# A change to a kernel

A Trainium2 kernel in Tile. Each change is traced through the code before it is run; then its result is given, and at the end why.

## The inputs

From the reference program:

~~~python
D_MODEL = 1024
BATCH = 1
SEQ = 1024
DEPTH = 2
N_EVEN = (DEPTH + 1) // 2
N_ODD = DEPTH // 2
QBLK = 128
EPS = 1e-6
MASK_VALUE = -1e30
A_WIDTH = D_MODEL // 2
A_HEAD_DIM = 64
A_HEADS = A_WIDTH // (2 * A_HEAD_DIM)
B_WIDTH = D_MODEL - A_WIDTH
POOL_WINDOWS = (2, 4, 8, 16)
B_GROUPS = len(POOL_WINDOWS)
B_GROUP_DIM = B_WIDTH // B_GROUPS
AB_IN = 3 * A_WIDTH + B_WIDTH
C_HEAD_DIM = 64
C_Q_HEADS = D_MODEL // C_HEAD_DIM
C_KV_HEADS = 2
C_GROUP = C_Q_HEADS // C_KV_HEADS
C_WINDOW = 128
C_IN = (C_Q_HEADS + 2 * C_KV_HEADS) * C_HEAD_DIM
D_FF = 2816
CONV_W = 3
kernel_name = "hybrid_diffattn_pool_swa_sink_convffn"
_drawn_inputs = setup_inputs
def setup_inputs(seed: int = 0) -> dict:
    key = jax.random.key(seed)
    ks = jax.random.split(key, 24)
    f32 = jnp.float32
    nrm = lambda k, shape, s: jax.random.normal(k, shape, f32) * s
    return {
        "x": nrm(ks[0], (BATCH, SEQ, D_MODEL), 1.0),
        "ab_norm": 1.0 + nrm(ks[1], (N_EVEN, D_MODEL), 0.02),
        "ab_w_in": nrm(ks[2], (N_EVEN, D_MODEL, AB_IN), D_MODEL ** -0.5),
        "a_q_norm": 1.0 + nrm(ks[3], (N_EVEN, A_HEAD_DIM), 0.02),
        "a_k_norm": 1.0 + nrm(ks[4], (N_EVEN, A_HEAD_DIM), 0.02),
        "a_lambda": nrm(ks[5], (N_EVEN, 4, A_HEAD_DIM), 0.1),
        "a_sub_norm": 1.0 + nrm(ks[6], (N_EVEN, 2 * A_HEAD_DIM), 0.02),
        "b_w_group": nrm(ks[7], (N_EVEN, B_GROUPS, B_GROUP_DIM, B_GROUP_DIM), B_GROUP_DIM ** -0.5),
        "b_scale": 1.0 + nrm(ks[8], (N_EVEN, B_WIDTH), 0.1),
        "ab_w_out": nrm(ks[9], (N_EVEN, A_WIDTH + B_WIDTH, D_MODEL), (A_WIDTH + B_WIDTH) ** -0.5),
        "c_norm": 1.0 + nrm(ks[10], (N_ODD, D_MODEL), 0.02),
        "c_w_in": nrm(ks[11], (N_ODD, D_MODEL, C_IN), D_MODEL ** -0.5),
        "c_q_norm": 1.0 + nrm(ks[12], (N_ODD, C_HEAD_DIM), 0.02),
        "c_k_norm": 1.0 + nrm(ks[13], (N_ODD, C_HEAD_DIM), 0.02),
        "c_sinks": nrm(ks[14], (N_ODD, C_Q_HEADS), 0.5),
        "c_w_out": nrm(ks[15], (N_ODD, C_Q_HEADS * C_HEAD_DIM, D_MODEL), (C_Q_HEADS * C_HEAD_DIM) ** -0.5),
        "f_norm": 1.0 + nrm(ks[16], (DEPTH, D_MODEL), 0.02),
        "f_w_up": nrm(ks[17], (DEPTH, D_MODEL, 2 * D_FF), D_MODEL ** -0.5),
        "f_conv": nrm(ks[18], (DEPTH, CONV_W, 2 * D_FF), CONV_W ** -0.5),
        "f_conv_b": nrm(ks[19], (DEPTH, 2 * D_FF), 0.02),
        "f_w_down": nrm(ks[20], (DEPTH, D_FF, D_MODEL), D_FF ** -0.5),
    }
def setup_inputs(seed=0):
    import zlib
    import numpy as np
    out = dict(_drawn_inputs(seed))
    spreads = {}
    factors = {'a_q_norm': 5.07,
     'a_k_norm': 6.421,
     'a_sub_norm': 5.006,
     'c_norm': 8.0,
     'c_q_norm': 8.0,
     'c_k_norm': 8.0,
     'f_norm': 3.395,
     'f_conv_b': 3.419,
     'c_sinks': 64.0}
    for name, (base, spread) in spreads.items():
        noise = np.random.default_rng([zlib.crc32(name.encode()), seed]).standard_normal(out[name].shape)
        drawn = base * np.exp(spread * noise) if base else spread * noise
        out[name] = __import__('jax').numpy.asarray(drawn.astype(out[name].dtype))
    for name, factor in factors.items():
        out[name] = (out[name] * factor).astype(out[name].dtype)
    return out
~~~

## The kernel

This version passes the check below.

~~~python
import math
from contextlib import ExitStack
import numpy as np
import concourse.bacc as _bacc
import concourse.bass as bass
import concourse.tile as tile
from concourse import mybir
from concourse.bass_utils import run_bass_kernel_spmd as _run
from concourse._compat import with_exitstack
F32 = mybir.dt.float32
F32R = mybir.dt.float32r
I32 = mybir.dt.int32
AF = mybir.ActivationFunctionType
ALU = mybir.AluOpType
AX = mybir.AxisListType
P = 128
D = 1024
S = 1024
ND = D // P
NB = S // P
HALF = 512
NF = 22
EPS = 1e-6
BIG = 1e30
AH = 4
LAM_INIT = 0.8 - 0.6 * math.exp(-0.3 * 0)
WINDOWS = (2, 4, 8, 16)
NG = 4
PAR_NORM = 0
PAR_AQ, PAR_AK, PAR_SUB, PAR_CQ, PAR_CK = 32, 33, 34, 35, 36
PAR_BS = 37
PAR_SINK = 41
PAR_N = 57
class Trunk:
    def __init__(self, ctx, tc, I, out):
        self.tc, self.nc, self.I, self.out = tc, tc.nc, I, out
        mk = lambda name, bufs, **k: ctx.enter_context(tc.tile_pool(name=name, bufs=bufs, **k))
        self.pc = mk("const", 1)
        self.pa = mk("acts", 1)
        self.pw = mk("weights", 1)
        self.pt = mk("small", 4)
        self.ps = mk("psum", 1, space=bass.MemoryType.PSUM)
        self.pd = mk("spill", 1, space=bass.MemoryType.DRAM)
        self.n = 0
    BUFS = {"x": 8, "xg": 16, "g": 9, "t": 5, "wr": 2, "ws": 8}
    def big(self, tag, dt=F32, shape=(P, 1024)):
        self.n += 1
        return self.pa.tile(list(shape), dt, name=f"{tag}_{self.n}", tag=tag, bufs=self.BUFS[tag])
    def half(self, dt=F32, shape=(P, 512)):
        self.n += 1
        return self.pa.tile(list(shape), dt, name=f"hf_{self.n}", tag="hf", bufs=4)
    def small(self, cols, tag, dt=F32, bufs=2):
        self.n += 1
        return self.pt.tile([P, cols], dt, name=f"{tag}_{self.n}", tag=tag, bufs=bufs)
    BANKS = {"s": 3, "q": 3, "d": 2}
    def bank(self, tag="q"):
        self.n += 1
        return self.ps.tile([P, 512], F32, name=f"ps{tag}_{self.n}", tag="ps" + tag, bufs=self.BANKS[tag])
    def mm3(self, out, pairs):
        k = 0
        n = 3 * len(pairs)
        for (ah, al), (bh, bl) in pairs:
            for a, b in ((ah, bh), (ah, bl), (al, bh)):
                self.nc.tensor.matmul(out, a, b, start=(k == 0), stop=(k == n - 1))
                k += 1
    def urgent(self):
        return self.tc.high_priority(offset=4000)
    def split(self, raw, hi, lo, eng=None):
        nc = self.nc
        nc.scalar.activation(hi, raw, AF.Copy)
        (eng or nc.vector).tensor_tensor(out=lo, in0=raw, in1=hi.bitcast(F32), op=ALU.subtract)
    def weave(self, main, side, rate):
        credit = 0.0
        for cost in main:
            credit += cost * rate
            while credit > 0:
                step = next(side, None)
                if step is None:
                    break
                credit -= step
    @staticmethod
    def drain(gen):
        for _ in gen:
            pass
    def load_split(self, src, tag="ws", shape=(P, 1024)):
        nc = self.nc
        raw = self.big("wr", F32, shape)
        nc.sync.dma_start(raw[:], src)
        hi = self.big(tag, F32R, shape)
        lo = self.big(tag, F32R, shape)
        with self.urgent():
            self.split(raw[:], hi[:], lo[:], nc.gpsimd)
        return hi, lo
    def rsqrt(self, out, z, cols):
        nc = self.nc
        seed = self.small(cols, "seed", I32, bufs=1)
        nc.vector.tensor_scalar(seed[:], z.bitcast(I32), -0.5, float(0x5F3759DF), ALU.mult, ALU.add)
        zh = self.small(cols, "zh", bufs=1)
        nc.vector.tensor_scalar(zh[:], z, -0.5, None, ALU.mult)
        y = seed[:].bitcast(F32)
        for it in range(3):
            t = self.small(cols, "nt", bufs=1)
            nc.vector.tensor_tensor(out=t[:], in0=y, in1=y, op=ALU.mult)
            nc.vector.tensor_tensor(out=t[:], in0=t[:], in1=zh[:], op=ALU.mult)
            if it < 2:
                yn = self.small(cols, "ny")
                dst = yn[:]
            else:
                dst = out
            nc.vector.scalar_tensor_tensor(
                out=dst, in0=t[:], scalar=1.5, in1=y, op0=ALU.add, op1=ALU.mult)
            y = dst
    def setup(self):
        nc, I = self.nc, self.I
        c = lambda name, cols, dt=F32: self.pc.tile([P, cols], dt, name=name, tag=name)
        self.par = c("par", PAR_N)
        nc.sync.dma_start(self.par[:], I["params"])
        self.idn = c("idn", P)
        nc.sync.dma_start(self.idn[:], I["ident"])
        self.cnt = c("cnt", 16)
        nc.sync.dma_start(self.cnt[:], I["counts"])
        nc.vector.reciprocal(self.cnt[:], self.cnt[:])
        self.gq = c("gq", 2)
        nc.vector.tensor_scalar(self.gq[:, 0:1], self.par[:, PAR_AQ:PAR_AQ + 1], -0.125, None, ALU.mult)
        nc.vector.tensor_scalar(self.gq[:, 1:2], self.par[:, PAR_CQ:PAR_CQ + 1], -0.125, None, ALU.mult)
        self.subg = c("subg", 1)
        nc.vector.tensor_scalar(
            self.subg[:], self.par[:, PAR_SUB:PAR_SUB + 1], 1.0 - LAM_INIT, None, ALU.mult)
        self.nsink = c("nsink", 16)
        nc.vector.tensor_scalar(
            self.nsink[:], self.par[:, PAR_SINK:PAR_SINK + 16], -1.0, None, ALU.mult)
        lam = self.half()
        nc.sync.dma_start(lam[:, :256], I["lam"])
        lp = lam[:, :256].rearrange("p (a b d) -> p a b d", a=2, b=2)
        pv = lam[:, 256:384].rearrange("p (a d) -> p a d", a=2)
        nc.vector.tensor_tensor(out=pv, in0=lp[:, :, 0, :], in1=lp[:, :, 1, :], op=ALU.mult)
        ls = c("lamsum", 2)
        nc.vector.tensor_reduce(ls[:], pv, axis=AX.X, op=ALU.add)
        le = c("lamexp", 2)
        nc.scalar.activation(le[:], ls[:], AF.Exp)
        self.neglam = c("neglam", 1)
        nc.vector.scalar_tensor_tensor(
            out=self.neglam[:], in0=le[:, 1:2], scalar=LAM_INIT, in1=le[:, 0:1],
            op0=ALU.subtract, op1=ALU.subtract)
    def norm_begin(self, idx):
        self.nidx = idx
        self.nxg = [(self.big("xg", F32R), self.big("xg", F32R)) for _ in range(ND)]
        self.nacc = [None, None]
        self.nr = self.small(NB, "r", bufs=2)
        self.nrbc = self.big("rbc")
    BUFS["rbc"] = 1
    def norm_feed(self, d, h, x):
        nc = self.nc
        sl = slice(h * HALF, (h + 1) * HALF)
        g = self.par[:, PAR_NORM + 8 * self.nidx + d:PAR_NORM + 8 * self.nidx + d + 1]
        hi, lo = self.nxg[d]
        nc.scalar.activation(hi[:, sl], x, AF.Copy, scale=g)
        nc.vector.scalar_tensor_tensor(
            out=lo[:, sl], in0=x, scalar=g, in1=hi[:, sl].bitcast(F32), op0=ALU.mult, op1=ALU.subtract)
        sq = self.half()
        nc.scalar.activation(sq[:], x, AF.Square)
        if d == 0:
            self.nacc[h] = sq
        else:
            acc = self.nacc[h]
            nc.gpsimd.tensor_tensor(out=acc[:], in0=acc[:], in1=sq[:], op=ALU.add)
    def norm_stats(self, h):
        nc = self.nc
        acc = self.nacc[h]
        pt = self.bank()
        for b in range(4):
            nc.tensor.transpose(pt[:, b * P:(b + 1) * P], acc[:, b * P:(b + 1) * P], self.idn[:])
        ms = self.small(4, "ms")
        nc.vector.tensor_reduce(ms[:], pt[:].rearrange("p (b f) -> p b f", b=4), axis=AX.X, op=ALU.add)
        z = self.small(4, "z")
        nc.vector.tensor_scalar(z[:], ms[:], 1.0 / D, EPS, ALU.mult, ALU.add)
        r = self.nr[:, 4 * h:4 * h + 4]
        self.rsqrt(r, z[:], 4)
        pb = self.bank()
        for b in range(4):
            nc.tensor.matmul(
                pb[:, b * P:(b + 1) * P],
                self.nr[:, 4 * h + b:4 * h + b + 1].to_broadcast([P, P]), self.idn[:],
                start=True, stop=True)
        nc.scalar.activation(self.nrbc[:, h * HALF:(h + 1) * HALF], pb[:], AF.Copy)
    def norm_done(self):
        return self.nxg, self.nr, self.nrbc
    def contract(self, ws, gs, x, after=None):
        nc = self.nc
        order = [(d, h) for d in range(ND) for h in range(2)]
        if after is not None:
            order = [(d, h) for h in range(2) for d in range(ND)]
        for d, h in order:
                yield 0.65 * len(ws)
                po = self.bank("dq"[d % 2])
                self.mm3(po[:], [((wh[:, d * P:(d + 1) * P], wl[:, d * P:(d + 1) * P]), g(h))
                                 for (wh, wl), g in zip(ws, gs)])
                xs = x[d][:, h * HALF:(h + 1) * HALF]
                with self.urgent():
                    nc.vector.tensor_tensor(out=xs, in0=po[:], in1=xs, op=ALU.add)
                if after is not None:
                    after(d, h, xs)
                    if d == ND - 1:
                        after(None, h, None)
    def ffn(self, layer, x, norm, after, begin=lambda: None):
        nc, I = self.nc, self.I
        xg, r, rbc = norm
        self.n += 1
        conv = self.pc.tile([P, 8 * NF], F32, name=f"conv_{self.n}", tag="conv", bufs=1)
        nc.sync.dma_start(conv[:], I["conv"][layer])
        def up_weights(i):
            return [self.load_split(I["w_up"][layer, 2 * i + k]) for k in range(2)]
        def convolve(ps, f):
            cw = lambda k: conv[:, 4 * f + k:4 * f + k + 1]
            hr = self.big("t")
            for h in range(2):
                sl = slice(h * HALF, (h + 1) * HALF)
                nc.vector.tensor_tensor(out=hr[:, sl], in0=ps[h][:], in1=rbc[:, sl], op=ALU.mult)
            c = self.big("t")
            nc.scalar.activation(c[:], hr[:], AF.Identity, bias=cw(3), scale=cw(2))
            nc.vector.scalar_tensor_tensor(
                out=c[:, 1:], in0=hr[:, :S - 1], scalar=cw(1), in1=c[:, 1:], op0=ALU.mult, op1=ALU.add)
            nc.vector.scalar_tensor_tensor(
                out=c[:, 2:], in0=hr[:, :S - 2], scalar=cw(0), in1=c[:, 2:], op0=ALU.mult, op1=ALU.add)
            return c
        def up(i, w):
            pss = [[None, None], [None, None]]
            order = [(0, 0), (1, 0), (0, 1), (1, 1)] if i == 0 else [(0, 0), (0, 1), (1, 0), (1, 1)]
            for k, h in order:
                wh, wl = w[k]
                sl = slice(h * HALF, (h + 1) * HALF)
                pss[k][h] = self.bank("s")
                self.mm3(pss[k][h][:], [((wh[:, d * P:(d + 1) * P], wl[:, d * P:(d + 1) * P]),
                                          (xg[d][0][:, sl], xg[d][1][:, sl])) for d in range(ND)])
            cg = convolve(pss[0], 2 * i)
            th = self.big("t")
            nc.scalar.activation(th[:], cg[:], AF.Tanh, scale=0.5)
            nc.vector.scalar_tensor_tensor(
                out=th[:], in0=th[:], scalar=1.0, in1=cg[:], op0=ALU.add, op1=ALU.mult)
            cu = convolve(pss[1], 2 * i + 1)
            nc.vector.scalar_tensor_tensor(
                out=cu[:], in0=th[:], scalar=0.5, in1=cu[:], op0=ALU.mult, op1=ALU.mult)
            gh, gl = self.big("g", F32R), self.big("g", F32R)
            self.split(cu[:], gh[:], gl[:])
            return gh, gl
        def acc(g):
            gh, gl = g
            return lambda h: (gh[:, h * HALF:(h + 1) * HALF], gl[:, h * HALF:(h + 1) * HALF])
        def down_weights(i):
            return [self.load_split(I["w_down"][layer, i + k]) for k in range(2)]
        steps = [("up", 0), ("up", 1)]
        for i in range(0, NF - 4, 2):
            steps += [("up", i + 2), ("down", i), ("up", i + 3)]
        steps += [("up", NF - 2), ("up", NF - 1), ("down", NF - 4), ("down", NF - 2)]
        load = {"up": up_weights, "down": down_weights}
        gs = {}
        w = load["up"](0)
        for n, (kind, i) in enumerate(steps):
            wn = load[steps[n + 1][0]](steps[n + 1][1]) if n + 1 < len(steps) else None
            if kind == "up":
                gs[i] = up(i, w)
            else:
                last = i == NF - 2
                if last:
                    begin()
                self.drain(self.contract(w, [acc(gs[i]), acc(gs[i + 1])], x, after if last else None))
            w = wn
    def in_weights(self, src):
        return [self.load_split(src[k], shape=(P, 4, 256)) for k in range(2)]
    def in_tokens(self, w, xg, b):
        po = self.bank("d")
        out = po[:, 0:256]
        n = 0
        for d in range(ND):
            wh, wl = w[d // 4]
            xh, xl = (t[:, b * P:(b + 1) * P] for t in xg[d])
            for a, m in ((xh, wh), (xh, wl), (xl, wh)):
                self.nc.tensor.matmul(out, a, m[:, d % 4, :], start=(n == 0), stop=(n == 23))
                n += 1
        return out, po[:, 256:]
    def head_stats(self, po, sq, ms, raw):
        nc = self.nc
        with self.urgent():
            nc.scalar.activation(raw, po, AF.Copy)
            nc.scalar.activation(sq, po, AF.Square)
            nc.vector.tensor_reduce(
                ms, sq.rearrange("p (g e) -> p g e", e=64), axis=AX.X, op=ALU.add)
    def head_norm(self, ms, r, k, raws, blocks):
        nc = self.nc
        cols = NB * k
        msv = ms[:].rearrange("p (b k) -> p b k", k=k)
        rb = r[:, :, None].to_broadcast([P, NB, k])
        z = self.small(cols, "hz", bufs=1)
        zv = z[:].rearrange("p (b k) -> p b k", k=k)
        nc.vector.tensor_tensor(out=zv, in0=msv, in1=rb, op=ALU.mult)
        nc.vector.tensor_tensor(out=zv, in0=zv, in1=rb, op=ALU.mult)
        nc.vector.tensor_scalar(z[:], z[:], 1.0 / 64, EPS, ALU.mult, ALU.add)
        R = self.small(cols, "hr", bufs=1)
        self.rsqrt(R[:], z[:], cols)
        Rv = R[:].rearrange("p (b k) -> p b k", k=k)
        nc.vector.tensor_tensor(out=Rv, in0=Rv, in1=rb, op=ALU.mult)
        for i, raw in enumerate(raws):
            v = raw[:].rearrange("p (b k e) -> p b k e", b=blocks, k=k)
            nc.vector.tensor_tensor(
                out=v, in0=v,
                in1=Rv[:, i * blocks:(i + 1) * blocks, :, None].to_broadcast([P, blocks, k, 64]),
                op=ALU.mult)
    def stack_q(self, get, gain, dsts):
        nc = self.nc
        for h in range(2):
            pt = self.bank()
            for b in range(4):
                nc.tensor.transpose(pt[:, b * P:(b + 1) * P], get(4 * h + b), self.idn[:])
            sl = slice(h * HALF, (h + 1) * HALF)
            for m, dst in enumerate(dsts):
                rows, other = slice(m * 64, (m + 1) * 64), slice((1 - m) * 64, (2 - m) * 64)
                nc.scalar.activation(dst[rows, sl], pt[rows, :], AF.Copy, scale=gain[rows, :])
                nc.vector.scalar_tensor_tensor(
                    out=dst[other, sl], in0=pt[rows, :], scalar=gain[rows, :], in1=dst[rows, sl].bitcast(F32),
                    op0=ALU.mult, op1=ALU.subtract)
    def stack_k(self, get, gain, his, lo):
        nc = self.nc
        for h in range(2):
            pt = self.bank()
            for b in range(4):
                nc.tensor.transpose(pt[:, b * P:(b + 1) * P], get(4 * h + b), self.idn[:])
            sl = slice(h * HALF, (h + 1) * HALF)
            for m, hi in enumerate(his):
                rows, other = slice(m * 64, (m + 1) * 64), slice((1 - m) * 64, (2 - m) * 64)
                nc.scalar.activation(hi[rows, sl], pt[rows, :], AF.Copy, scale=gain[rows, :])
                nc.scalar.activation(hi[other, sl], pt[rows, :], AF.Copy, scale=gain[rows, :])
                nc.vector.scalar_tensor_tensor(
                    out=lo[rows, sl], in0=pt[rows, :], scalar=gain[rows, :], in1=hi[rows, sl].bitcast(F32),
                    op0=ALU.mult, op1=ALU.subtract)
    def scores(self, out, m, q, k, qs, ks):
        nc = self.nc
        his, lo = k
        rows = slice(m * 64, (m + 1) * 64)
        nc.tensor.matmul(out, q[:, qs], his[m][:, ks], start=True, stop=False)
        nc.tensor.matmul(out, q[rows, qs], lo[rows, ks], start=False, stop=True)
    def project_qk(self, w, norm, raws):
        xg, r, _ = norm
        raws += [self.big("x"), self.big("x")]
        ms = self.small(NB * 4, "hms", bufs=2)
        for b in range(NB):
            po, sq = self.in_tokens(w, xg, b)
            self.head_stats(po, sq, ms[:, 4 * b:4 * b + 4],
                            raws[b // 4][:, (b % 4) * 256:(b % 4 + 1) * 256])
            if b == NB - 1:
                self.head_norm(ms, r, 4, raws, 4)
            yield 2.6
    def project_v(self, w, norm, raws):
        xg, r, _ = norm
        raws += [self.big("x"), self.big("x")]
        for b in range(NB):
            po, _ = self.in_tokens(w, xg, b)
            with self.urgent():
                self.nc.scalar.activation(
                    raws[b // 4][:, (b % 4) * 256:(b % 4 + 1) * 256], po, AF.Copy, scale=r[:, b:b + 1])
            yield 2.6
    def split_v(self, raws):
        vs = []
        for i in range(4):
            v = self.big("g", F32R, (P, 2, 2, 2, P))
            src = raws[i // 2][:, (i % 2) * 512:(i % 2 + 1) * 512].rearrange("p (b h e) -> p b h e", b=2, h=2)
            for b in range(2):
                hi, lo = v[:, b, :, 0, :], v[:, b, :, 1, :]
                self.split(src[:, b], hi, lo)
            vs.append(v)
        return vs
    def a_attend(self, h, raws, vs, o):
        nc, I = self.nc, self.I
        tab = self.big("t")
        nc.sync.dma_start(tab[:], I["tab_a"][h])
        q = [self.big("g", F32R) for _ in range(2)]
        k = ([self.big("g", F32R) for _ in range(2)], self.big("g", F32R))
        get = lambda o: (lambda b: raws[b // 4][:, (b % 4) * 256 + o:(b % 4) * 256 + o + P])
        self.stack_q(get(0), self.gq[:, 0:1], q)
        self.stack_k(get(P), self.par[:, PAR_AK:PAR_AK + 1], *k)
        yield 8.0
        ms = self.small(NB, "oms")
        r0 = self.small(NB, "r0")
        for j in range(NB):
            n = (j + 1) * P
            l = self.small(2, "l")
            ps = []
            for m in range(2):
                p = self.big("t")
                low = 3e38
                for c in range(0, n, HALF):
                    w = min(HALF, n - c)
                    e = max(w, 256)
                    s = self.bank("s")
                    self.scores(s[:, :e], m, q[m], k, slice(j * P, (j + 1) * P), slice(c, c + e))
                    mn = self.small(1, "mn")
                    nc.vector.tensor_tensor_reduce(
                        out=p[:, c:c + w], in0=s[:, :w], in1=tab[:, S - n + c:S - n + c + w],
                        scale=1.0, scalar=low, op0=ALU.add, op1=ALU.min, accum_out=mn[:])
                    low = mn[:]
                nc.scalar.activation(p[:, :n], p[:, :n], AF.Exp, bias=mn[:], scale=-1.0,
                                     accum_out=l[:, m:m + 1])
                ps.append(p)
                yield 0.3 + 0.14 * (j + 1)
            rl = self.small(2, "rl")
            nc.vector.reciprocal(rl[:], l[:])
            nc.vector.tensor_copy(r0[:, j:j + 1], rl[:, 0:1])
            al = self.small(1, "al")
            nc.vector.scalar_tensor_tensor(
                out=al[:], in0=l[:, 0:1], scalar=self.neglam[:], in1=rl[:, 1:2],
                op0=ALU.mult, op1=ALU.mult)
            at = ps[0]
            nc.vector.scalar_tensor_tensor(
                out=at[:, :n], in0=ps[1][:, :n], scalar=al[:], in1=at[:, :n], op0=ALU.mult, op1=ALU.add)
            po = self.bank()
            for c in range(0, n, HALF):
                w = min(HALF, n - c)
                pt = self.bank()
                for kb in range(w // P):
                    nc.tensor.transpose(
                        pt[:, kb * P:(kb + 1) * P], at[:, c + kb * P:c + (kb + 1) * P], self.idn[:])
                th, tl = self.half(F32R), self.half(F32R)
                self.split(pt[:, :w], th[:, :w], tl[:, :w])
                for kb in range(w // P):
                    b = c // P + kb
                    v = vs[b // 2][:, b % 2, h % 2].rearrange("p t e -> p (t e)")
                    for t, tt in enumerate((th, tl)):
                        nc.tensor.matmul(po[:, :256], tt[:, kb * P:(kb + 1) * P], v,
                                         start=(b == 0 and t == 0), stop=(b == j and t == 1))
            ob = o[:, j * P:(j + 1) * P]
            nc.vector.tensor_reduce(
                ob, po[:, :256].rearrange("p (t e) -> p e t", t=2), axis=AX.X, op=ALU.add)
            nc.scalar.activation(po[:, 256:384], ob, AF.Square, accum_out=ms[:, j:j + 1])
            yield 0.8 + 0.28 * (j + 1)
        z = self.small(NB, "oz")
        nc.vector.tensor_tensor(out=z[:], in0=ms[:], in1=r0[:], op=ALU.mult)
        nc.vector.tensor_tensor(out=z[:], in0=z[:], in1=r0[:], op=ALU.mult)
        nc.vector.tensor_scalar(z[:], z[:], 1.0 / P, EPS, ALU.mult, ALU.add)
        R = self.small(NB, "oR")
        self.rsqrt(R[:], z[:], NB)
        nc.vector.tensor_tensor(out=R[:], in0=R[:], in1=r0[:], op=ALU.mult)
        ov = o[:].rearrange("p (b e) -> p b e", b=NB)
        nc.vector.tensor_tensor(
            out=ov, in0=ov, in1=R[:, :, None].to_broadcast([P, NB, P]), op=ALU.mult)
        for c in range(2):
            pt = self.bank()
            for b in range(4):
                nc.tensor.transpose(pt[:, b * P:(b + 1) * P], ov[:, 4 * c + b, :], self.idn[:])
            nc.scalar.activation(o[:, c * HALF:(c + 1) * HALF], pt[:], AF.Copy, scale=self.subg[:])
        yield 3.0
    def a_pool(self, g, w, wg, norm, dst):
        nc = self.nc
        xg, _, rbc = norm
        wh, wl = w
        u = self.big("x")
        for h in range(2):
            sl = slice(h * HALF, (h + 1) * HALF)
            pu = self.bank("s")
            self.mm3(pu[:], [((wh[:, d * P:(d + 1) * P], wl[:, d * P:(d + 1) * P]),
                              (xg[d][0][:, sl], xg[d][1][:, sl])) for d in range(ND)])
            nc.vector.tensor_tensor(out=u[:, sl], in0=pu[:], in1=rbc[:, sl], op=ALU.mult)
        win = WINDOWS[g]
        s, step = u, 1
        while step < win:
            t = self.big("t")
            nc.vector.tensor_tensor(out=t[:, step:], in0=s[:, step:], in1=s[:, :S - step], op=ALU.add)
            nc.scalar.activation(t[:, :step], s[:, :step], AF.Copy)
            s, step = t, 2 * step
        nc.vector.tensor_tensor(
            out=s[:, :win - 1], in0=s[:, :win - 1], in1=self.cnt[:, :win - 1], op=ALU.mult)
        nc.vector.scalar_tensor_tensor(
            out=s[:, win - 1:], in0=s[:, win - 1:], scalar=1.0 / win, in1=u[:, win - 1:],
            op0=ALU.mult, op1=ALU.subtract)
        nc.vector.tensor_tensor(
            out=s[:, :win - 1], in0=s[:, :win - 1], in1=u[:, :win - 1], op=ALU.subtract)
        ph, pl = self.big("g", F32R), self.big("g", F32R)
        self.split(s[:], ph[:], pl[:])
        m = self.big("t")
        gh, gl = (t[:, g * P:(g + 1) * P] for t in wg)
        for h in range(2):
            sl = slice(h * HALF, (h + 1) * HALF)
            po = self.bank()
            self.mm3(po[:], [((gh, gl), (ph[:, sl], pl[:, sl]))])
            nc.scalar.activation(m[:, sl], po[:], AF.Copy, scale=self.par[:, PAR_BS + g:PAR_BS + g + 1])
        nc.sync.dma_start(dst, m[:])
    def load_x(self, src):
        x = [self.big("x") for _ in range(ND)]
        for h in range(2):
            for d in range(ND):
                sl = slice(h * HALF, (h + 1) * HALF)
                self.nc.sync.dma_start(x[d][:, sl], src[d * P:(d + 1) * P, sl])
        return x
    def halves(self, t):
        hi, lo = t
        return lambda h: (hi[:, h * HALF:(h + 1) * HALF], lo[:, h * HALF:(h + 1) * HALF])
    def split_mix(self, m, tag):
        hi, lo = self.big(tag, F32R), self.big(tag, F32R)
        self.split(m[:], hi[:], lo[:], self.nc.gpsimd)
        return hi, lo
    def layer_a(self, w, norm, bd, after):
        I = self.I
        nc = self.nc
        raw = self.half()
        nc.sync.dma_start(raw[:], I["w_group"])
        wg = (self.half(F32R), self.half(F32R))
        self.split(raw[:], wg[0][:], wg[1][:])
        for g in range(4):
            wn = self.load_split(I["a_u"][g + 1]) if g < 3 else self.in_weights(I["a_qk"][0])
            self.a_pool(g, w, wg, norm, bd[g * P:(g + 1) * P, :])
            w = wn
        qk = [[] for _ in range(AH)]
        va, vb = [], []
        wv = self.in_weights(I["a_v"][0])
        self.drain(self.project_qk(w, norm, qk[0]))
        w = self.in_weights(I["a_qk"][1])
        self.drain(self.project_v(wv, norm, va))
        def dense():
            wn = self.in_weights(I["a_v"][1])
            yield from self.project_qk(w, norm, qk[1])
            w2 = self.in_weights(I["a_qk"][2])
            yield from self.project_v(wn, norm, vb)
            w3 = self.in_weights(I["a_qk"][3])
            yield from self.project_qk(w2, norm, qk[2])
            yield from self.project_qk(w3, norm, qk[3])
        side = dense()
        mixes = []
        vs = self.split_v(va)
        for h in range(AH - 1):
            mixes.append(self.big("x"))
            if h == 2:
                vs = self.split_v(vb)
            self.weave(self.a_attend(h, qk[h], vs, mixes[h]), side, (0.95, 0.95, 0.8)[h])
        self.drain(side)
        def project_out():
            am = [self.split_mix(mixes[i], "xg") for i in range(2)]
            m2.append(self.split_mix(mixes[2], "xg"))
            x.extend(self.load_x(I["xT"]))
            yield from self.contract([self.load_split(I["a_out"][i]) for i in range(2)],
                                     [self.halves(m) for m in am], x)
            for k in (4, 6):
                ws = [self.load_split(I["a_out"][k + i]) for i in range(2)]
                bm = []
                for i in range(2):
                    raw = self.big("wr")
                    nc.sync.dma_start(raw[:], bd[(k - 4 + i) * P:(k - 3 + i) * P, :])
                    bm.append(self.split_mix(raw, "xg"))
                yield from self.contract(ws, [self.halves(m) for m in bm], x)
        x, m2 = [], []
        side = project_out()
        o3 = self.big("rbc")
        self.weave(self.a_attend(3, qk[3], vs, o3), side, 1.3)
        m3 = self.split_mix(o3, "g")
        ws = [self.load_split(I["a_out"][2 + i]) for i in range(2)]
        self.drain(side)
        self.norm_begin(1)
        self.drain(self.contract(ws, [self.halves(m) for m in (m2[0], m3)], x, after))
        return x
    def c_project_kv(self, w, norm):
        nc = self.nc
        xg, r, _ = norm
        raw = self.big("x")
        ms = self.small(NB * 2, "hms", bufs=2)
        vh, vl = self.big("g", F32R), self.big("g", F32R)
        for b in range(NB):
            po, sq = self.in_tokens(w, xg, b)
            sl = slice(b * P, (b + 1) * P)
            self.head_stats(po[:, :P], sq[:, :P], ms[:, 2 * b:2 * b + 2], raw[:, sl])
            nc.scalar.activation(vh[:, sl], po[:, P:], AF.Copy, scale=r[:, b:b + 1])
            nc.vector.scalar_tensor_tensor(
                out=vl[:, sl], in0=po[:, P:], scalar=r[:, b:b + 1], in1=vh[:, sl].bitcast(F32),
                op0=ALU.mult, op1=ALU.subtract)
        self.head_norm(ms, r, 2, [raw], NB)
        k = ([self.big("g", F32R) for _ in range(2)], self.big("g", F32R))
        self.stack_k(lambda b: raw[:, b * P:(b + 1) * P], self.par[:, PAR_CK:PAR_CK + 1], *k)
        return k, (vh, vl)
    def c_attend(self, g, raws, k, v, o):
        nc, I = self.nc, self.I
        tab = self.big("t")
        nc.sync.dma_start(tab[:], I["tab_c"][g])
        tabv = tab[:].rearrange("p (i c) -> p i c", i=4)
        q = [self.big("g", F32R) for _ in range(4)]
        for t in range(2):
            get = lambda b: raws[b // 4][:, (b % 4) * 256 + t * P:(b % 4) * 256 + (t + 1) * P]
            self.stack_q(get, self.gq[:, 1:2], (q[t], q[2 + t]))
        yield 5.0
        for j in range(NB):
            p = self.big("t")
            sv = [self.bank("s") for _ in range(2)]
            pv = p[:].rearrange("p (i c) -> p i c", i=4)
            c0 = 0 if j == 0 else (j - 1) * P
            w = P if j == 0 else 2 * P
            mn = self.small(4, "cmn")
            l = self.small(4, "cl")
            for i in range(4):
                self.scores(sv[i // 2][:, (i % 2) * 256:(i % 2 + 1) * 256], i // 2, q[i], k,
                            slice(j * P, (j + 1) * P), slice(c0, c0 + 256))
                nc.vector.tensor_tensor_reduce(
                    out=pv[:, i, :w], in0=sv[i // 2][:, (i % 2) * 256:(i % 2) * 256 + w], in1=tabv[:, i, 256 - w:], scale=1.0,
                    scalar=self.nsink[:, 4 * g + i:4 * g + i + 1], op0=ALU.add, op1=ALU.min,
                    accum_out=mn[:, i:i + 1])
                nc.scalar.activation(pv[:, i, :w], pv[:, i, :w], AF.Exp, bias=mn[:, i:i + 1],
                                     scale=-1.0, accum_out=l[:, i:i + 1])
            es = self.small(4, "es")
            nc.vector.tensor_tensor(
                out=es[:], in0=mn[:], in1=self.par[:, PAR_SINK + 4 * g:PAR_SINK + 4 * g + 4], op=ALU.add)
            nc.scalar.activation(es[:], es[:], AF.Exp)
            nc.vector.tensor_tensor(out=l[:], in0=l[:], in1=es[:], op=ALU.add)
            rl = self.small(4, "crl")
            nc.vector.reciprocal(rl[:], l[:])
            nc.vector.tensor_tensor(
                out=pv[:, :, :w], in0=pv[:, :, :w],
                in1=rl[:, :, None].to_broadcast([P, 4, w]), op=ALU.mult)
            po = self.bank()
            nk = w // P
            for kv in range(2):
                pt = self.bank()
                for kb in range(nk):
                    for t in range(2):
                        nc.tensor.transpose(
                            pt[:, (2 * kb + t) * P:(2 * kb + t + 1) * P],
                            pv[:, 2 * kv + t, kb * P:(kb + 1) * P], self.idn[:])
                th, tl = self.half(F32R), self.half(F32R)
                self.split(pt[:, :2 * w], th[:, :2 * w], tl[:, :2 * w])
                sl = lambda kb: slice((c0 // P + kb) * P, (c0 // P + kb + 1) * P)
                ts = lambda kb: slice(kb * 256, (kb + 1) * 256)
                self.mm3(po[:, kv * 256:(kv + 1) * 256],
                         [((v[0][:, sl(kb)], v[1][:, sl(kb)]), (th[:, ts(kb)], tl[:, ts(kb)]))
                          for kb in range(nk)])
            oc = slice((j % 4) * P, (j % 4 + 1) * P)
            for kv in range(2):
                rows = slice(64 * kv, 64 * kv + 64)
                nc.scalar.activation(
                    o[j // 4][rows, :, oc],
                    po[rows, kv * 256:(kv + 1) * 256].rearrange("p (t q) -> p t q", t=2), AF.Copy)
            yield 4.0
    def layer_c(self, norm, xd, after):
        I = self.I
        k, v = self.c_project_kv(self.in_weights(I["c_kv"]), norm)
        qs = [[] for _ in range(NG)]
        w0 = self.in_weights(I["c_q"][0])
        self.drain(self.project_qk(w0, norm, qs[0]))
        def dense():
            for g in range(1, NG):
                yield from self.project_qk(self.in_weights(I["c_q"][g]), norm, qs[g])
        shape = (P, 2, HALF)
        def split_o(o, tag):
            hs = []
            for h in range(2):
                hi, lo = self.big(tag, F32R, shape), self.big(tag, F32R, shape)
                self.split(o[h][:], hi[:], lo[:], self.nc.gpsimd)
                hs.append((hi, lo))
            return [(lambda h, t=t: (hs[h][0][:, t, :], hs[h][1][:, t, :])) for t in range(2)]
        side = dense()
        os = []
        for g in range(NG - 1):
            os.append([self.big("x", F32, shape) for _ in range(2)])
            self.weave(self.c_attend(g, qs[g], k, v, os[g]), side, 0.6)
        self.drain(side)
        x, sp = [], []
        def project_out():
            sp.extend(split_o(os[g], "xg") for g in range(NG - 1))
            x.extend(self.load_x(xd))
            for g in range(NG - 1):
                ws = [self.load_split(I["c_out"][2 * g + t]) for t in range(2)]
                yield from self.contract(ws, sp[g], x)
        side = project_out()
        o3 = [self.big("rbc", F32, shape), self.big("t", F32, shape)]
        self.weave(self.c_attend(3, qs[3], k, v, o3), side, 1.5)
        g3 = split_o(o3, "g")
        ws = [self.load_split(I["c_out"][6 + t]) for t in range(2)]
        self.drain(side)
        self.norm_begin(3)
        self.drain(self.contract(ws, g3, x, after))
        return x
    def feed(self, spill=None):
        def after(d, h, xs):
            if d is None:
                self.norm_stats(h)
            else:
                self.norm_feed(d, h, xs)
                if spill is not None:
                    self.nc.sync.dma_start(spill[d * P:(d + 1) * P, h * HALF:(h + 1) * HALF], xs)
        return after
    def run(self):
        w = self.load_split(self.I["a_u"][0])
        self.setup()
        xd = self.pd.tile([D, S], F32, name="xd", tag="xd")
        x = self.load_x(self.I["xT"])
        self.norm_begin(0)
        f = self.feed()
        for h in range(2):
            for d in range(ND):
                f(d, h, x[d][:, h * HALF:(h + 1) * HALF])
            f(None, h, None)
        bd = self.pd.tile([512, S], F32, name="bd", tag="bd")
        x = self.layer_a(w, self.norm_done(), bd, self.feed())
        norm = self.norm_done()
        self.ffn(0, x, norm, self.feed(xd), lambda: self.norm_begin(2))
        x = self.layer_c(self.norm_done(), xd, self.feed())
        norm = self.norm_done()
        def store(d, h, xs):
            if d is not None:
                self.nc.sync.dma_start(
                    self.out[d * P:(d + 1) * P, h * HALF:(h + 1) * HALF], xs)
        self.ffn(1, x, norm, store)
@with_exitstack
def trunk_kernel(ctx: ExitStack, tc: tile.TileContext, I, out):
    Trunk(ctx, tc, I, out).run()
def _constants():
    p = np.arange(P, dtype=np.float64)[:, None]
    tab_a = np.zeros((AH, P, S), np.float32)
    rel = p + (S - P) - np.arange(S)[None, :]
    for h in range(AH):
        slope = 2.0 ** (-8.0 * (h + 1) / AH)
        tab_a[h] = np.where(rel >= 0, slope * rel, BIG)
    rel = P + p - np.arange(2 * P)[None, :]
    valid = (rel >= 0) & (rel < P)
    tab_c = np.zeros((NG, P, 4, 2 * P), np.float32)
    for g in range(NG):
        for i in range(4):
            hd = 8 * (i // 2) + 2 * g + i % 2
            slope = np.float32(2.0 ** (-8.0 * (hd + 1) / 16))
            tab_c[g, :, i] = np.where(valid, slope * rel.astype(np.float32), np.float32(BIG))
    counts = np.tile(np.arange(1, 17, dtype=np.float32)[None], (P, 1))
    return tab_a, tab_c.reshape(NG, P, 1024), counts, np.eye(P, dtype=np.float32)
def kernel(x, ab_norm, ab_w_in, a_q_norm, a_k_norm, a_lambda, a_sub_norm, b_w_group, b_scale,
           ab_w_out, c_norm, c_w_in, c_q_norm, c_k_norm, c_sinks, c_w_out,
           f_norm, f_w_up, f_conv, f_conv_b, f_w_down):
    A = lambda a: np.asarray(a)
    C = np.ascontiguousarray
    x, ab_w_in, c_w_in = A(x), A(ab_w_in), A(c_w_in)
    f_w_up, f_w_down, f_conv, f_conv_b = A(f_w_up), A(f_w_down), A(f_conv), A(f_conv_b)
    cols = lambda v: A(v).reshape(-1, P).T
    twice = lambda v: np.concatenate([A(v).reshape(64, 1)] * 2, axis=0)
    heads = [8 * (i // 2) + 2 * g + i % 2 for g in range(NG) for i in range(4)]
    row = lambda v: np.broadcast_to(A(v).reshape(1, -1), (P, A(v).size))
    params = np.concatenate([
        cols(ab_norm), cols(A(f_norm)[0]), cols(c_norm), cols(A(f_norm)[1]),
        twice(a_q_norm), twice(a_k_norm), cols(a_sub_norm), twice(c_q_norm), twice(c_k_norm),
        cols(b_scale), row(A(c_sinks)[0][heads])], axis=1)
    def chunks(w, n):
        return w.reshape(ND, P, -1, n).transpose(2, 1, 0, 3)
    wa = ab_w_in[0]
    qk = np.concatenate([wa[:, :512].reshape(D, 4, 1, P), wa[:, 512:1024].reshape(D, 4, 1, P)], axis=2)
    a_qk = chunks(qk.reshape(D, 1024), 256).reshape(4, P, 2, 1024).transpose(0, 2, 1, 3)
    a_v = chunks(wa[:, 1024:1536], 256).reshape(2, P, 2, 1024).transpose(0, 2, 1, 3)
    a_u = chunks(wa[:, 1536:], P).reshape(4, P, 1024)
    wc = c_w_in[0]
    order = [hd for g in range(NG) for hd in (2 * g, 8 + 2 * g, 2 * g + 1, 9 + 2 * g)]
    cq = wc[:, :1024].reshape(D, 16, 64)[:, order].reshape(D, 1024)
    c_q = chunks(cq, 256).reshape(4, P, 2, 1024).transpose(0, 2, 1, 3)
    c_kv = chunks(wc[:, 1024:], 256).reshape(P, 2, 1024).transpose(1, 0, 2)
    c_out = A(c_w_out)[0].reshape(16, 64, D)[order].reshape(ND, P, D)
    w_up = np.stack([
        chunks(np.stack([f_w_up[l][:, :NF * P].reshape(D, NF, P),
                         f_w_up[l][:, NF * P:].reshape(D, NF, P)], axis=2).reshape(D, 2 * NF * P), P)
        .reshape(2 * NF, P, 1024) for l in range(2)])
    cw = np.concatenate([f_conv, f_conv_b[:, None, :]], axis=1)
    conv = cw.reshape(2, 4, 2, NF, P).transpose(0, 4, 3, 2, 1).reshape(2, P, NF * 2 * 4)
    tab_a, tab_c, counts, ident = _constants()
    ins = {
        "xT": x[0].T, "params": params, "lam": row(a_lambda), "ident": ident, "counts": counts,
        "tab_a": tab_a, "tab_c": tab_c, "conv": conv,
        "a_qk": a_qk, "a_v": a_v, "a_u": a_u,
        "w_group": A(b_w_group)[0].transpose(1, 0, 2).reshape(P, 512),
        "a_out": A(ab_w_out)[0].reshape(ND, P, D),
        "c_q": c_q, "c_kv": c_kv, "c_out": c_out,
        "w_up": w_up, "w_down": f_w_down.reshape(2, NF, P, D),
    }
    ins = {k: C(v) for k, v in ins.items()}
    nc = _bacc.Bacc("TRN2", target_bir_lowering=False, num_devices=1)
    aps, arrays = {}, []
    for i, (k, v) in enumerate(ins.items()):
        aps[k] = nc.dram_tensor(f"in_{i}_dram", v.shape, mybir.dt.from_np(v.dtype), kind="ExternalInput").ap()
    out = nc.dram_tensor("out_0_dram", (D, S), F32, kind="ExternalOutput").ap()
    with tile.TileContext(nc, schedule_with_timeline_sim=True) as tc:
        trunk_kernel(tc, aps, out)
    nc.finalize()
    r = _run(nc, [{f"in_{i}_dram": v for i, v in enumerate(ins.values())}], core_ids=[0])
    return C(r.results[0]["out_0_dram"].T)[None]
~~~

## The check

Each version is built for the chip and then run in the instruction-level simulator with its race detector on. The run must end, and the outputs must be finite and agree with the reference within bounds. A version can fail by a data race, a semaphore race, a deadlock, NaN or inf, wrong values, a read of memory that it has not written, or a refusal by the build. The simulator fills memory that was never written with NaN and refuses most reads of bytes that still belong to an earlier tile. Tile gives a tile its slot at its first write; tiles of one tag take their slots in the order in which the code first writes them, while other ready work may be reordered; a deadlock over slots is found when the kernel is built.

## Change 1, to the kernel above

~~~diff
--- before.py
+++ after.py
@@ -26,6 +26,8 @@
 LAM_INIT = 0.8 - 0.6 * math.exp(-0.3 * 0)
 WINDOWS = (2, 4, 8, 16)
 NG = 4
+RATES_A = (0.95, 0.95, 0.95, 1.2)
+RATES_C = (0.65, 0.65, 0.65, 1.2)
 PAR_NORM = 0
 PAR_AQ, PAR_AK, PAR_SUB, PAR_CQ, PAR_CK = 32, 33, 34, 35, 36
 PAR_BS = 37
@@ -63,8 +65,8 @@
             for a, b in ((ah, bh), (ah, bl), (al, bh)):
                 self.nc.tensor.matmul(out, a, b, start=(k == 0), stop=(k == n - 1))
                 k += 1
-    def urgent(self):
-        return self.tc.high_priority(offset=4000)
+    def urgent(self, offset=4000):
+        return self.tc.high_priority(offset=offset)
     def split(self, raw, hi, lo, eng=None):
         nc = self.nc
         nc.scalar.activation(hi, raw, AF.Copy)
@@ -185,14 +187,14 @@
         nc.scalar.activation(self.nrbc[:, h * HALF:(h + 1) * HALF], pb[:], AF.Copy)
     def norm_done(self):
         return self.nxg, self.nr, self.nrbc
-    def contract(self, ws, gs, x, after=None):
+    def contract(self, ws, gs, x, after=None, banks="dq"):
         nc = self.nc
         order = [(d, h) for d in range(ND) for h in range(2)]
         if after is not None:
             order = [(d, h) for h in range(2) for d in range(ND)]
         for d, h in order:
                 yield 0.65 * len(ws)
-                po = self.bank("dq"[d % 2])
+                po = self.bank(banks[d % len(banks)])
                 self.mm3(po[:], [((wh[:, d * P:(d + 1) * P], wl[:, d * P:(d + 1) * P]), g(h))
                                  for (wh, wl), g in zip(ws, gs)])
                 xs = x[d][:, h * HALF:(h + 1) * HALF]
@@ -521,38 +523,40 @@
             w3 = self.in_weights(I["a_qk"][3])
             yield from self.project_qk(w2, norm, qk[2])
             yield from self.project_qk(w3, norm, qk[3])
-        side = dense()
+        x, am = [], {}
+        def project_out():
+            for i in range(2):
+                am[i] = self.split_mix(mixes[i], "xg")
+            x.extend(self.load_x(I["xT"]))
+            for k in (4, 6, 0):
+                ws = [self.load_split(I["a_out"][k + i]) for i in range(2)]
+                ms = []
+                for i in range(2):
+                    if k == 0:
+                        ms.append(am[i])
+                        continue
+                    raw = self.big("wr")
+                    nc.sync.dma_start(raw[:], bd[(k - 4 + i) * P:(k - 3 + i) * P, :])
+                    ms.append(self.split_mix(raw, "xg"))
+                yield from self.contract(ws, [self.halves(m) for m in ms], x, banks="d")
+        def chain(*gens):
+            for gen in gens:
+                yield from gen()
+        side = chain(dense, project_out)
         mixes = []
         vs = self.split_v(va)
-        for h in range(AH - 1):
-            mixes.append(self.big("x"))
+        for h in range(AH):
+            mixes.append(self.big("x" if h < AH - 1 else "rbc"))
             if h == 2:
                 vs = self.split_v(vb)
-            self.weave(self.a_attend(h, qk[h], vs, mixes[h]), side, (0.95, 0.95, 0.8)[h])
-        self.drain(side)
-        def project_out():
-            am = [self.split_mix(mixes[i], "xg") for i in range(2)]
-            m2.append(self.split_mix(mixes[2], "xg"))
-            x.extend(self.load_x(I["xT"]))
-            yield from self.contract([self.load_split(I["a_out"][i]) for i in range(2)],
-                                     [self.halves(m) for m in am], x)
-            for k in (4, 6):
-                ws = [self.load_split(I["a_out"][k + i]) for i in range(2)]
-                bm = []
-                for i in range(2):
-                    raw = self.big("wr")
-                    nc.sync.dma_start(raw[:], bd[(k - 4 + i) * P:(k - 3 + i) * P, :])
-                    bm.append(self.split_mix(raw, "xg"))
-                yield from self.contract(ws, [self.halves(m) for m in bm], x)
-        x, m2 = [], []
-        side = project_out()
-        o3 = self.big("rbc")
-        self.weave(self.a_attend(3, qk[3], vs, o3), side, 1.3)
-        m3 = self.split_mix(o3, "g")
+            self.weave(self.a_attend(h, qk[h], vs, mixes[h]), side, RATES_A[h])
+            if h == 2:
+                am[2] = self.split_mix(mixes[2], "xg")
+        am[3] = self.split_mix(mixes[3], "g")
         ws = [self.load_split(I["a_out"][2 + i]) for i in range(2)]
         self.drain(side)
         self.norm_begin(1)
-        self.drain(self.contract(ws, [self.halves(m) for m in (m2[0], m3)], x, after))
+        self.drain(self.contract(ws, [self.halves(am[i]) for i in (2, 3)], x, after))
         return x
     def c_project_kv(self, w, norm):
         nc = self.nc
@@ -649,23 +653,25 @@
                 self.split(o[h][:], hi[:], lo[:], self.nc.gpsimd)
                 hs.append((hi, lo))
             return [(lambda h, t=t: (hs[h][0][:, t, :], hs[h][1][:, t, :])) for t in range(2)]
-        side = dense()
-        os = []
-        for g in range(NG - 1):
-            os.append([self.big("x", F32, shape) for _ in range(2)])
-            self.weave(self.c_attend(g, qs[g], k, v, os[g]), side, 0.6)
-        self.drain(side)
-        x, sp = [], []
+        x, os, sp = [], [], []
         def project_out():
-            sp.extend(split_o(os[g], "xg") for g in range(NG - 1))
+            for g in range(NG - 2):
+                sp.append(split_o(os[g], "xg"))
             x.extend(self.load_x(xd))
             for g in range(NG - 1):
                 ws = [self.load_split(I["c_out"][2 * g + t]) for t in range(2)]
-                yield from self.contract(ws, sp[g], x)
-        side = project_out()
-        o3 = [self.big("rbc", F32, shape), self.big("t", F32, shape)]
-        self.weave(self.c_attend(3, qs[3], k, v, o3), side, 1.5)
-        g3 = split_o(o3, "g")
+                yield from self.contract(ws, sp[g], x, banks="d")
+        def chain(*gens):
+            for gen in gens:
+                yield from gen()
+        side = chain(dense, project_out)
+        for g in range(NG):
+            last = g == NG - 1
+            os.append([self.big("rbc" if last else "x", F32, shape), self.big("t" if last else "x", F32, shape)])
+            self.weave(self.c_attend(g, qs[g], k, v, os[g]), side, RATES_C[g])
+            if g == NG - 2:
+                sp.append(split_o(os[g], "xg"))
+        g3 = split_o(os[NG - 1], "g")
         ws = [self.load_split(I["c_out"][6 + t]) for t in range(2)]
         self.drain(side)
         self.norm_begin(3)
@@ -673,10 +679,12 @@
         return x
     def feed(self, spill=None):
         def after(d, h, xs):
-            if d is None:
-                self.norm_stats(h)
-            else:
-                self.norm_feed(d, h, xs)
+            with self.urgent(8000):
+                if d is None:
+                    self.norm_stats(h)
+                else:
+                    self.norm_feed(d, h, xs)
+            if d is not None:
                 if spill is not None:
                     self.nc.sync.dma_start(spill[d * P:(d + 1) * P, h * HALF:(h + 1) * HALF], xs)
         return after
~~~

### Trace

1. The diff, hunk by hunk.
- `RATES_A`, `RATES_C`: new weave rates.
- `urgent(offset)`: a priority parameter.
- `contract(..., banks="dq")`: selectable PSUM tag; the side calls use `"d"` only (2 banks).
- `layer_a`: one `side = chain(dense, project_out)` runs through all four heads. `mixes[3]` is on `rbc`, `am[2]` is split after head 2, and the contract order is k = 4, 6, 0. Touches tags `x` (8), `xg` (16), `wr` (2), `ws` (8), `psd`.
- `layer_c`: the same chaining; `sp[2]` is appended after g = 2. The `drain(side)` between phases is removed in both layers.
- `feed`: norm work under `urgent(8000)`.

2. Layer A: is each `qk[h]` filled before use, and when does `project_out` start? `dense` yields 32 steps of 2.6. `a_attend` yields 8.0, then per j two of `0.3 + 0.14 * (j + 1)` and one `0.8 + 0.28 * (j + 1)`, then 3.0. The j loop sums to 11.2 + 0.56·36 = 31.36, the head to 42.36. `credit` restarts at 0 per weave.
- h = 0: 42.36·0.95 = 40.24, /2.6 = 15.5, so 16 steps: `qk[1]` and `vb`.
- h = 1: 16 more steps: `qk[2]`, `qk[3]`. Step 32 yields after `head_norm`, and `dense` is suspended there.
- h = 2: the first cost of 8.0 gives credit 7.6, `next(side)` leaves `dense` and enters `project_out`.
All inputs exist in time. `mixes[0]`, `mixes[1]` are complete when split. But `project_out` now begins a whole head earlier than before.

3. Tag `x` at that point in layer A. `load_x` makes 8 tiles on 8 slots. Head 2 has traced only `stack_q`/`stack_k`, which release `qk[2]` (2 tiles); `split_v(vb)` has released `vb`; the two splits release `mixes[0]`, `mixes[1]`. Still held: `qk[3]`, two tiles, written in `project_qk` and last read by `get(0)`/`get(P)` in head 3's stacking. `mixes[2]` has no slot, since its first write is `nc.vector.tensor_reduce(ob, po[:, :256]...)` at j = 0 of head 2, traced after the loads. First-write order on the tag: x[0]..x[7], then `mixes[2]`.
- Free slots: 8 − 2 = 6, taken by x[0]..x[5].
- x[6], x[7] need the `qk[3]` slots.
- `mixes[2]` needs a further slot after those.

4. Can x[6], x[7] be served? That requires head 3's stacking, which writes five new `g` tiles (`q` 2, `k` 3). During head 2 the `g` tag holds `vs` (4) plus head 2's q/k (5) = 9 = `BUFS["g"]`. Those five free only when head 2's j = 7 `scores` have run. Each j needs two `t` tiles (5 slots); `at = ps[0]` frees after the transposes, which need `self.bank()` on tag `q` (3 banks). Each j's `po` holds a `q` bank at least until the `tensor_reduce` into `ob`, a write to `mixes[2]`. With that write blocked, `po` of j = 0, 1, 2 hold banks; at j = 2, `po` is first written after its `pt`, so all three end up held and j = 3's `pt` has none. The `t` slots then run out (`tab` plus four `p`), and j = 7's `scores` never all run. The cycle: `mixes[2]` waits behind x[6], x[7]; these wait for head 3's stacking; that waits for head 2 to finish; head 2 waits for `mixes[2]`.

5. Would reordering escape it? Suppose x[6], x[7] obtained the `qk[3]` slots. All 8 slots are then residual tiles, read by the last call `self.contract(ws, [self.halves(am[i]) for i in (2, 3)], x, after)`, which needs `am[2] = self.split_mix(mixes[2], "xg")`, and then by `ffn`. `mixes[2]` is ninth on a tag of 8 and waits on tiles whose release depends on itself. In the passing code `m2.append(self.split_mix(mixes[2], "xg"))` stands before `load_x`, after head 2 ended, so only `qk[3]` was held and head 3's stacking had already been traced. That ordering went with the removed `drain(side)` and the separate weave. The cycle does not depend on timing, and `high_priority` does not alter first-write order within a tag.

6. Does a Python error come before scheduling? Layer C: `c_attend` yields 5.0 + 8·4.0 = 37; ·0.65 = 24.05, /2.6 = 9.25, so 10 steps per weave. `dense` has 24 steps.
- g = 0: steps 1–10, `qs[1]` done at 8.
- g = 1: steps 11–20, `qs[2]` done at 16.
- g = 2: first credit 3.25 takes 2 steps, leaving −1.95; each j adds 2.6 and takes one step: j = 0 step 23, j = 1 step 24, j = 2 enters `project_out` with credit 0.65.
`split_o(os[0])`, `split_o(os[1])` exist. Contract steps cost `0.65 * len(ws)` = 1.3; j = 2 takes 1, j = 3..7 about 2 each, roughly 11 of the 16 steps of `sp[0]`. `sp[2]` is appended before it is indexed. No IndexError arises.

7. Tag `x` in layer C. At j = 2 of g = 2: `os[2][0]` is written and live, `qs[3]` holds 2, and `os[2][1]` is first written at j = 4 via `o[j // 4]`, after the 8 loads. x[0..7] live to the final store, which needs `sp[2]`, built from `os[2][1]`. This is a second cycle of the same kind.

8. Layer A trace completion. `am[0]`, `am[1]` are set before k = 0; `am[2]`, `am[3]` are set before the last contract. In head 2, 40.24/1.3 gives about 31 side steps, head 3 takes the remaining 17. `ws` for k = 4, 6, 0 uses 4 tiles each of 8. `xg`: the norm's 16 tiles release after `project_qk(w3, ...)`, then 4 + 4 + 4 + 2 = 14 fit. No shape or key fault here.

9. `banks="d"`: `banks[d % 1]` is always `"d"`; each `po` is its own tile, begun with `start=(k == 0)` in `mm3` and freed by the vector add. Two banks rotate, after `in_tokens` has finished with them. Engines and operands are as in the `dq` form: PSUM plus SBUF on VectorE, legal.

10. `mixes[3]` on `rbc` is first written in head 3, after the last `rbc` read in `a_pool`. `urgent(8000)` shifts priority only; the spill DMA still follows `norm_feed` under `d is not None`.

11. Weighing. Tracing completes without an exception (steps 6, 8). The first fault is the `x` slot cycle of layer A (steps 3–5), certain on every schedule: the ninth tile `mixes[2]` is needed to free the eight ahead of it. Layer C's cycle (step 7) ranks second. The forecast is that the build finds a deadlock over slots, before any values are computed.

Verdict before the run: it deadlocks (chance of passing: 3 in 100).

### Result

The version deadlocked.

~~~text
DeadlockException: Deadlock detected!
Tile conv_2532_13809 (needed by I-13810, InstDMACopy from kernel.py::212) is waiting for a slot of tag 'conv' of pool 'const' (bufs=1); all of that tag's slots are held by conv_1063_4909.
Tile x_600_3211 (needed by I-3219, InstDMACopy from kernel.py::492) is waiting for a slot of tag 'x' of pool 'acts' (bufs=8); all of that tag's slots are held by x_484_2644, x_485_2645, x_594_3205, x_595_3206, x_596_3207, x_597_3208, x_598_3209, x_599_3210.
Tile wr_985_4607 (needed by I-4608, InstDMACopy from kernel.py::90) is waiting for a slot of tag 'wr' of pool 'acts' (bufs=2); all of that tag's slots are held by wr_816_4024, wr_819_4030.
Tile ws_817_4026 (needed by I-4028, InstActivation from kernel.py::72) is waiting for a slot of tag 'ws' of pool 'acts' (bufs=8); all of that tag's slots are held by ws_603_3231, ws_604_3232, ws_606_3237, ws_607_3238, ws_705_3590, ws_706_3591, ws_708_3596, ws_709_3597.
Tile psq_677_3478 (needed by I-3479, InstMatmult from kernel.py::421) is waiting for a slot of tag 'psq' of pool 'psum' (bufs=3); all of that tag's slots are held by psq_631_3324, psq_646_3372, psq_661_3423.
Tile psd_693_3538 (needed by I-3539, InstMatmult from kernel.py::66) is waiting for a slot of tag 'psd' of pool 'psum' (bufs=2); all of that tag's slots are held by psd_680_3497, psd_681_3505.
Tile t_747_3727 (needed by I-3732, InstCustomDveAnt from kernel.py::398) is waiting for a slot of tag 't' of pool 'acts' (bufs=5); all of that tag's slots are held by t_580_3150, t_667_3449, t_683_3514, t_718_3621, t_741_3707.
Tile pss_768_3810 (needed by I-3811, InstMatmult from kernel.py::341) is waiting for a slot of tag 'pss' of pool 'psum' (bufs=3); all of that tag's slots are held by pss_748_3728, pss_750_3733, pss_766_3805.
If the tiles on a line above must be live at the same time, raise bufs= for their tag or give some of them another tag.
  line 783, in kernel: with tile.TileContext(nc, schedule_with_timeline_sim=True) as tc:
~~~

## Trying a fix

Steps 3 and 4 found it: `x_600` is x[6], `x_594` to `x_599` are x[0] to x[5], and `x_484`, `x_485` are `qk[3]`. The three held `psq` tiles are the `po` banks. Both `load_x` calls must wait for the third head's or group's split, mending step 7's cycle too.

~~~diff
--- before.py
+++ after.py
@@ -528,4 +528,6 @@
             for i in range(2):
                 am[i] = self.split_mix(mixes[i], "xg")
+            while 2 not in am:
+                yield 1e9
             x.extend(self.load_x(I["xT"]))
             for k in (4, 6, 0):
@@ -658,4 +660,6 @@
             for g in range(NG - 2):
                 sp.append(split_o(os[g], "xg"))
+            while len(sp) < NG - 1:
+                yield 1e9
             x.extend(self.load_x(xd))
             for g in range(NG - 1):
~~~

The large yield stops the side work until the next weave, whose first side step follows the last stacking, so all eight `x` slots can free before the loads. Before the loads, `os` 6 and `qs[3]` 2 make at most 8 `x` tiles in layer C. The `xg` count is 14 in A and 12 in C; each suspended contract plus the last weights fills 8 `ws`. Both gates open before `drain(side)`. The main remaining risk is the changed order under `urgent(8000)`. Chance of passing: 87 in 100.

The patched version passed the check.

The run confirms that the slot cycle is gone; it was not run on a chip. The patch cures the fault but adds more order than needed. "must wait for the third head's or group's split" is false: a load traced after the first writes of `mixes[2]` and `os[2][1]` suffices. It gives up the loads and contractions during head 2 and group 2. A gate inside head 2 and inside group 2, after these writes, is another place; this follows from the slot rule. Layer C's gate was not tested alone.

## Why change 1 failed

The deciding rule is Tile's: slots of one tag go out in first-write order, against the 8 of `BUFS["x"]`. A tile that a running head needs in order to finish must therefore not be first written behind long-lived tiles that wait for that head. Before the change, `drain(side)` and the separate `project_out` weave put the loads after head 2's end and head 3's stacking. In layer C they came after group 2's end and group 3's stacking.

On a chip. The build stops while the instructions are being ordered, so no program exists and nothing reaches a chip.

The trace in hindsight. The deciding steps 3 and 4 hold, and the message matches them. The counts of steps 2, 6 and 8 recompute (42.36, 16 steps, 24.05, 11, 31 and 17, 14). The error arose as a deadlock, which settles that no Python exception came earlier. Step 7's layer C cycle is not shown by the message; it follows from the code, and the patched version gates that load too. Step 5 took from the slot-order rule that priority does not lift the cycle; the patched version passes with `urgent(8000)` kept.

To carry over. When interleaved generators are chained or their rates change, run the credit arithmetic to find where each side phase starts, then list the first writes on every shared tag in that order. Check that no tile needed to release the holders is first written after long-lived tiles that fill the tag.
